# Reordering the Vector engine's steps in the general norm path: scaling, low-half splits and the sample columns

A Trainium2 kernel in raw Bass, reviewed for correctness before it was run.

## The reference

~~~python
import jax, jax.numpy as jnp
from jax import lax
import numpy as np
D_MODEL = 1024
BATCH = 1
SEQ = 512
DEPTH = 2
DEC_BATCH = 8
DEC_SEQ = 1
PAST_LEN = 4096
PAGE_SIZE = 128
CHUNK = 128
A_GROUPS = 4
D_A = D_MODEL // 2
A_GROUP_DIM = D_A // A_GROUPS
D_B = D_MODEL // 2
CONV_B_WIDTH = 3
D_C = D_MODEL // 2
CONV_C_WIDTH = 31
N_BRANCHES = 3
D_BR = D_MODEL // 2
D_IN = 2 * D_A + 3 * D_B + 2 * D_C + N_BRANCHES * D_MODEL
N_KEYS = 128
N_EXPERTS = N_KEYS * N_KEYS
PEER_HEADS = 8
PEER_TOPK = 16
D_KEY = 256
D_KEY_HALF = D_KEY // 2
PEER_BLOCK = 128
EPS = 1e-6
kernel_name = "gated_branch_chunkmlp_shortconv_conformer_peer_decode"
def rmsnorm(x, g):
    xf = x.astype(jnp.float32)
    y = xf * lax.rsqrt(jnp.mean(xf * xf, axis=-1, keepdims=True) + EPS)
    return (y * g.astype(jnp.float32)).astype(x.dtype)
def layernorm(x, g, b):
    xf = x.astype(jnp.float32)
    mu = jnp.mean(xf, axis=-1, keepdims=True)
    var = jnp.mean(jnp.square(xf - mu), axis=-1, keepdims=True)
    y = (xf - mu) * lax.rsqrt(var + EPS)
    return (y * g.astype(jnp.float32) + b.astype(jnp.float32)).astype(x.dtype)
def causal_dwconv(hist, z, w):
    width, ch = w.shape
    zz = jnp.concatenate([hist.astype(z.dtype), z], axis=1)
    y = lax.conv_general_dilated(zz, w[:, None, :].astype(z.dtype), window_strides=(1,), padding='VALID',
                                 dimension_numbers=('NWC', 'WIO', 'NWC'), feature_group_count=ch)
    return y, zz[:, -(width - 1):]
def chunk_spatial_gate(u, v, w_s, b_s):
    bsz, t, _ = v.shape
    pad = (-t) % CHUNK
    vp = jnp.pad(v, ((0, 0), (0, pad), (0, 0)))
    nc = vp.shape[1] // CHUNK
    vc = vp.reshape(bsz, nc, CHUNK, A_GROUPS, A_GROUP_DIM)
    mask = jnp.tril(jnp.ones((CHUNK, CHUNK), dtype=bool))
    w = jnp.where(mask[None], w_s, jnp.zeros_like(w_s)).astype(v.dtype)
    mixed = jnp.einsum('gts,bcsgd->bctgd', w, vc) + jnp.transpose(b_s).astype(v.dtype)[None, None, :, :, None]
    mixed = mixed.reshape(bsz, nc * CHUNK, D_A)[:, :t]
    return u * mixed
def peer(h, w_query, sub_keys, expert_u, expert_v):
    bsz, t, d = h.shape
    xf = h.reshape(bsz * t, d)
    n = xf.shape[0]
    pad = (-n) % PEER_BLOCK
    blocks = jnp.pad(xf, ((0, pad), (0, 0))).reshape(-1, PEER_BLOCK, d)
    def one_block(xb):
        q = (xb @ w_query).reshape(PEER_BLOCK, PEER_HEADS, 2, D_KEY_HALF)
        s = jnp.einsum('thpk,hpnk->thpn', q, sub_keys).astype(jnp.float32)
        s_top, i_top = lax.top_k(s, PEER_TOPK)
        cand = s_top[:, :, 0, :, None] + s_top[:, :, 1, None, :]
        cand_idx = i_top[:, :, 0, :, None] * N_KEYS + i_top[:, :, 1, None, :]
        cand = cand.reshape(PEER_BLOCK, PEER_HEADS, PEER_TOPK * PEER_TOPK)
        cand_idx = cand_idx.reshape(PEER_BLOCK, PEER_HEADS, PEER_TOPK * PEER_TOPK)
        best, pos = lax.top_k(cand, PEER_TOPK)
        idx = jnp.take_along_axis(cand_idx, pos, axis=-1)
        g = jax.nn.softmax(best, axis=-1)
        u = expert_u[idx]
        v = expert_v[idx]
        a = jax.nn.gelu(jnp.einsum('td,thkd->thk', xb, u))
        return jnp.einsum('thk,thkd->td', (g * a.astype(jnp.float32)).astype(v.dtype), v)
    out = lax.map(one_block, blocks).reshape(-1, d)[:n]
    return out.reshape(bsz, t, d).astype(h.dtype)
def trunk_layer(x, c, hist_b, hist_c, norm_g, ada_w, ada_b, w_in, ln_a_g, ln_a_b, w_spatial, b_spatial,
                conv_b_w, conv_c_w, conv_c_b, ln_c_g, ln_c_b, w_branch, w_out,
                peer_w_query, peer_sub_keys, peer_u, peer_v):
    bsz, t, d = x.shape
    mod = (jax.nn.silu(c) @ ada_w + ada_b)[:, None, :]
    shift1, scale1, gate1, shift2, scale2, gate2 = jnp.split(mod, 6, axis=-1)
    h = rmsnorm(x, norm_g[0]) * (1.0 + scale1) + shift1
    z = h @ w_in
    sizes = [D_A, D_A, D_B, D_B, D_B, D_C, D_C]
    cuts = [int(s) for s in np.cumsum(sizes)]
    ua, va, hb, bb, cb, ac, gc, zg = jnp.split(z, cuts, axis=-1)
    ua = jax.nn.gelu(ua)
    va = layernorm(jax.nn.gelu(va), ln_a_g, ln_a_b)
    ya = chunk_spatial_gate(ua, va, w_spatial, b_spatial)
    conv_in_b = cb * hb
    conv_out_b, new_hist_b = causal_dwconv(hist_b, conv_in_b, conv_b_w)
    yb = bb * conv_out_b
    glu = ac * jax.nn.sigmoid(gc)
    conv_out_c, new_hist_c = causal_dwconv(hist_c, glu, conv_c_w)
    yc = jax.nn.silu(layernorm(conv_out_c + conv_c_b, ln_c_g, ln_c_b))
    gates = jax.nn.sigmoid(zg).reshape(bsz, t, N_BRANCHES, d)
    merged = (gates[:, :, 0] * (ya @ w_branch[0]) + gates[:, :, 1] * (yb @ w_branch[1])
              + gates[:, :, 2] * (yc @ w_branch[2]))
    x = x + gate1 * (merged @ w_out)
    h2 = rmsnorm(x, norm_g[1]) * (1.0 + scale2) + shift2
    x = x + gate2 * peer(h2, peer_w_query, peer_sub_keys, peer_u, peer_v)
    return x, va, new_hist_b, new_hist_c
def setup_inputs(seed: int = 0) -> dict:
    key = jax.random.key(seed)
    ks = jax.random.split(key, 30)
    f32 = jnp.float32
    nrm = lambda k, shape, s: jax.random.normal(k, shape, f32) * s
    return {
        "x_prompt": nrm(ks[0], (BATCH, SEQ, D_MODEL), 1.0),
        "x_sample": nrm(ks[1], (DEC_BATCH, DEC_SEQ, D_MODEL), 1.0),
        "c_prompt": nrm(ks[2], (BATCH, D_MODEL), 1.0),
        "c_sample": nrm(ks[3], (DEC_BATCH, D_MODEL), 1.0),
        "state_conv_b": nrm(ks[4], (DEPTH, DEC_BATCH, CONV_B_WIDTH - 1, D_B), 0.5),
        "state_conv_c": nrm(ks[5], (DEPTH, DEC_BATCH, CONV_C_WIDTH - 1, D_C), 0.5),
        "norm_g": 1.0 + nrm(ks[6], (DEPTH, 2, D_MODEL), 0.1),
        "final_g": 1.0 + nrm(ks[7], (D_MODEL,), 0.1),
        "ada_w": nrm(ks[8], (DEPTH, D_MODEL, 6 * D_MODEL), 0.5 * D_MODEL ** -0.5),
        "ada_b": nrm(ks[9], (DEPTH, 6 * D_MODEL), 0.05),
        "w_in": nrm(ks[10], (DEPTH, D_MODEL, D_IN), D_MODEL ** -0.5),
        "ln_a_g": 1.0 + nrm(ks[11], (DEPTH, D_A), 0.1),
        "ln_a_b": nrm(ks[12], (DEPTH, D_A), 0.1),
        "w_spatial": nrm(ks[13], (DEPTH, A_GROUPS, CHUNK, CHUNK), CHUNK ** -0.5),
        "b_spatial": 1.0 + nrm(ks[14], (DEPTH, A_GROUPS, CHUNK), 0.1),
        "conv_b_w": nrm(ks[15], (DEPTH, CONV_B_WIDTH, D_B), CONV_B_WIDTH ** -0.5),
        "conv_c_w": nrm(ks[16], (DEPTH, CONV_C_WIDTH, D_C), CONV_C_WIDTH ** -0.5),
        "conv_c_b": nrm(ks[17], (DEPTH, D_C), 0.1),
        "ln_c_g": 1.0 + nrm(ks[18], (DEPTH, D_C), 0.1),
        "ln_c_b": nrm(ks[19], (DEPTH, D_C), 0.1),
        "w_branch": nrm(ks[20], (DEPTH, N_BRANCHES, D_BR, D_MODEL), D_BR ** -0.5),
        "w_out": nrm(ks[21], (DEPTH, D_MODEL, D_MODEL), D_MODEL ** -0.5),
        "peer_w_query": nrm(ks[22], (DEPTH, D_MODEL, PEER_HEADS * D_KEY), D_MODEL ** -0.5),
        "peer_sub_keys": nrm(ks[23], (DEPTH, PEER_HEADS, 2, N_KEYS, D_KEY_HALF), D_KEY_HALF ** -0.5),
        "peer_u": nrm(ks[24], (DEPTH, N_EXPERTS, D_MODEL), D_MODEL ** -0.5),
        "peer_v": nrm(ks[25], (DEPTH, N_EXPERTS, D_MODEL), PEER_HEADS ** -0.5),
    }
def reference(x_prompt, x_sample, c_prompt, c_sample, state_conv_b, state_conv_c,
              norm_g, final_g, ada_w, ada_b, w_in, ln_a_g, ln_a_b, w_spatial, b_spatial,
              conv_b_w, conv_c_w, conv_c_b, ln_c_g, ln_c_b, w_branch, w_out,
              peer_w_query, peer_sub_keys, peer_u, peer_v):
    bp = x_prompt.shape[0]
    xp, xs = x_prompt, x_sample
    zero_b = jnp.zeros((bp, CONV_B_WIDTH - 1, D_B), x_prompt.dtype)
    zero_c = jnp.zeros((bp, CONV_C_WIDTH - 1, D_C), x_prompt.dtype)
    v_s_list, hb_p_list, hb_s_list, hc_p_list, hc_s_list = [], [], [], [], []
    for l in range(DEPTH):
        lw = (norm_g[l], ada_w[l], ada_b[l], w_in[l], ln_a_g[l], ln_a_b[l], w_spatial[l], b_spatial[l],
              conv_b_w[l], conv_c_w[l], conv_c_b[l], ln_c_g[l], ln_c_b[l], w_branch[l], w_out[l],
              peer_w_query[l], peer_sub_keys[l], peer_u[l], peer_v[l])
        xp, _, hb_p, hc_p = trunk_layer(xp, c_prompt, zero_b, zero_c, *lw)
        xs, v_s, hb_s, hc_s = trunk_layer(xs, c_sample, state_conv_b[l], state_conv_c[l], *lw)
        v_s_list.append(v_s)
        hb_p_list.append(hb_p)
        hb_s_list.append(hb_s)
        hc_p_list.append(hc_p)
        hc_s_list.append(hc_s)
    y_prompt = rmsnorm(xp, final_g)
    y_sample = rmsnorm(xs, final_g)
    new_chunk_v_sample = jnp.stack(v_s_list)
    new_conv_b_prompt = jnp.stack(hb_p_list)
    new_conv_b_sample = jnp.stack(hb_s_list)
    new_conv_c_prompt = jnp.stack(hc_p_list)
    new_conv_c_sample = jnp.stack(hc_s_list)
    return (y_prompt, y_sample, new_chunk_v_sample, new_conv_b_prompt, new_conv_b_sample,
            new_conv_c_prompt, new_conv_c_sample)
_drawn_inputs = setup_inputs
def setup_inputs(seed=0):
    import zlib
    import numpy as np
    out = dict(_drawn_inputs(seed))
    spreads = {}
    factors = {'b_spatial': 2.833, 'ln_c_g': 2.865, 'ln_c_b': 3.403}
    for name, (base, spread) in spreads.items():
        noise = np.random.default_rng([zlib.crc32(name.encode()), seed]).standard_normal(out[name].shape)
        drawn = base * np.exp(spread * noise) if base else spread * noise
        out[name] = __import__('jax').numpy.asarray(drawn.astype(out[name].dtype))
    for name, factor in factors.items():
        out[name] = (out[name] * factor).astype(out[name].dtype)
    return out
~~~

## The kernel before

This version passed the check below.

Parts that the change does not touch are left out, as marked.

~~~python
from contextlib import ExitStack
import concourse.bass as bass
from concourse import mybir
F32 = mybir.dt.float32
F32R = mybir.dt.float32r
U32 = mybir.dt.uint32
ALU = mybir.AluOpType
ACT = mybir.ActivationFunctionType
AX_X = mybir.AxisListType.X
P = 128
D = 1024
KC = D // P
SEQ = 512
NS = 8
T = SEQ + NS
HT = T // 2
H1P = SEQ - HT
NC = 1 + NS
DEPTH = 2
BC = 4
WB, WC = 3, 31
EPS = 1e-6
NMOD = 6 * KC
HEADS, TOPK = 8, 16
HP = 2 * HEADS
NBLK = 128
ND = 392
GT = T - ND
RT_TOK, RT_N = 98, 4
ROUTED = RT_N + 1
PIECES = 11
GS = 7
GB = 28
GBN = ND // GB
NSUB = ND // GS
PICKS = HEADS * TOPK
ROWS = 5
NEG = -3.0e38
T_V, T_U, T_B, T_C, T_BB, T_BR, T_O, T_Q, T_EU, T_ED = 0, 4, 8, 16, 24, 28, 64, 72, 88, 216
NT = T_ED + NBLK
RAW_PER_SLOT = NT // 4
MIX, FIRST_UP = 5, HP // 4
MIXED = MIX * FIRST_UP
# ... lines 44 to 46 left out
BATCHES = NMOD // 4
FIRST_BATCHES = 2 * KC // 4
FIRST_ORDER = (2, 3, 0, 1)
OWN_PAIRS = (3, 5, 7, 9, 11, 13, T_BB + 1, T_BB + 3, *range(T_BR, T_BR + 16, 2))
GAP_1, GAP_2 = T_V + 1, T_O + KC
NEXT_PAIRS = (*range(T_BR + 25, T_O, 2), T_O, GAP_2)
TILE_STEP = {4 * FIRST_BATCHES + n: (0, w) for n, w in enumerate(w for w in OWN_PAIRS for _ in range(2))}
# ... lines 54 to 58 left out
RAW_TILES = [g for g in sorted(TILE_STEP) if TILE_STEP[g][1] != GAP_1]
GROUPS = 4
CW = P // GROUPS
# ... lines 62 to 72 left out
M_BR, M_O, M_Q, M_EU, M_ED = 28, 76, 84, 100, 228
NM = M_ED + NBLK
G_BR, G_O, G_Q, G_EU, G_ED = 24, 72, 80, 96, 224
NG = G_ED // 2
G_FROM = FIRST_UP + ROUTED * PIECES
G_ON = G_FROM + 1
G_END = G_ON + NSUB
# ... lines 80 to 89 left out
BB_TAPS = (4, 6, 6, 6)
BR_TAPS = ((7, 7, 3, 6, 2, 2, 7, 7, 7, 6, 2, 2), (7, 7, 3, 6, 2, 2, 6, 6, 5, 0, 0, 0), (0,) * 12)
SAMPLES_AT = ((0, 4), (0, 5), (0, 10), (0, 11))
assert sum(BB_TAPS) + sum(map(sum, BR_TAPS)) == BC * WC
FIRST_ADD, LAST_ADD = 8, 124
# ... lines 95 to 100 left out
BATCH = PICKS // 8
AHEAD = BATCH + BATCH // 2
PAR = {}
# ... lines 104 to 109 left out
NPAR = _at
# ... lines 111 to 126 left out
UPDATE_ORDER = (4, 5, 6, 7, 0, 1, 2, 3)
def build(nc, stream, x_t, c_t, final_g, ada_params, params, hist_b, hist_c, sub_keys,
          y_out, v_out, hb_p, hb_s, hc_p, hc_s):
    hidden_dram = nc.dram_tensor("hidden_dram", (P, NBLK, ND), F32).ap()
    gate_dram = nc.dram_tensor("gate_dram", (GBN // 2, P, NBLK // 4, 2, 4 * GB), F32).ap()
    hid_tok = nc.dram_tensor("hid_tok", (P, NBLK, GT), F32).ap()
# ... lines 133 to 135 left out
    with ExitStack() as ctx:
        def sb(stack, name, shape, dt=F32):
            return stack.enter_context(nc.sbuf_tensor(name, shape, dt))
        def sem(name):
            return ctx.enter_context(nc.semaphore(name))
# ... lines 141 to 261 left out
        pg = ctx.enter_context(nc.psum_tensor("pg", [P, 2, 2, 512], F32))
        pm = ctx.enter_context(nc.psum_tensor("pm", [P, 4, 512], F32))
# ... lines 264 to 347 left out
        PARTS = ((0, 0, HT, 0, HT), (1, 0, H1P, HT, SEQ))
# ... lines 349 to 692 left out
                        if b == 2 and step == 0:
                            act.wait_ge(c_norm, l + 1)
                            for c in range(BC):
                                own.do(act.activation(ys[:, 2, c, :], ys[:, 2, c, :], ACT.Silu,
                                                      bias=p_("ln_c_b")[:, c:c + 1], scale=p_("ln_c_g")[:, c:c + 1]))
                            own.settle()
                            act.sem_inc(src_ready, 1)
                    own.restart()
                merged_hi(range(6, KC))
                prepare_roots()
                for k in range(KC):
                    ada_before(l, T_O + k)
                    act.wait_ge(prod, l * NM + (M_O + k + 1))
                    split(l, 0, T_O + 4 + k)
                    ada_after(l, T_O + k)
                    act.wait_ge(x_mid, l * KC + (k + 1))
                    square(l, 1, k)
                std(l, 1, 1.0 / D)
                modulate(l, 1)
                ada_after(l, GAP_2)
                own.restart()
                act.wait_ge(keys_in, (l + 1) * 16)
                def take_scores(l, i, s):
                    act.wait_ge(s_prod, l * HP + i * 4 + (s + 1) + 1)
                    act.wait_ge(s_used, l * (HP + 2) + i * 4 + (s + 1))
                    b = 2 * (s % 2)
                    own.do(act.copy(score[0:RT_TOK, s % 2, 0:4, :], pm[0:RT_TOK, b, :].rearrange("p (t n) -> p t n", t=4)))
                    own.do(act.copy(score[:, s % 2, 4, :], pm[:, b + 1, 0:P]))
                    own.settle()
                    act.sem_inc(s_copied, 1)
                for p in range(MIXED):
                    i, s = divmod(p, MIX)
                    if s < 4:
                        act.wait_ge(s_prod, l * HP + i * 4 + (s - 1 if s >= 1 else 0) + 1)
                        read_product(l, M_Q + p + 1, p, lambda h, s=s: q_t[:, s % 2, h * HT:(h + 1) * HT], ACT.Copy)
                        act.sem_inc(q_ready, 1)
                    else:
                        act.wait_ge(hid_out[i], l * (NBLK // 4) * 32 + 1)
                        read_product(l, M_Q + p + 1, p, lambda h, i=i: hid[:, i, h * HT:(h + 1) * HT], ACT.Gelu_apprx_tanh)
                        act.sem_inc(hid_ready, 1)
                    split(l, 0, T_Q + 4 + p)
                    if s:
                        take_scores(l, i, s - 1)
                    if s == MIX - 1:
                        own.restart()
                def split_m(m):
                    act.wait_ge(raw_in[m % 4], (l * RAW_PER_SLOT + (1 + m // 4)) * 16)
                    act.copy(ring(True, m % 4), raw[:, m % 4]).then_inc(hi_ready, 1)
                def gated_hi(g):
                    act.wait_ge(gated, l * 32 + (g + 1))
                    own.link(act.copy(gated_parts(g)[0][:, :, :], group_in(g)[0][:, :, :]))
                    act.sem_inc(ghi_ready, 1)
                def load_group(g):
                    hid_to, gate_to = group_in(g)
                    act.sem_inc(passed, 1)
                    act.dma_start(hid_to[:, :, :], hidden_dram[:, 4 * g:4 * g + 4, :]).then_inc(down_in[g % 3], 16)
                    act.dma_start(gate_to.rearrange("p (b z) x -> p b (z x)", z=2), gate_dram.rearrange("b p g z x -> p g b (z x)")[:, g]
                                  ).then_inc(down_in[g % 3], 16)
                def take_gates(n):
                    m, k = divmod(n, GB // GS)
                    act.wait_ge(g_prod, l * NSUB + (n + 1) + 2)
                    if k == 0:
                        act.wait_ge(g_out[m % 2], (l * (GBN // 2) + m // 2) * 16 + 1)
                    own.link(act.copy(gates_of(n), gate_parts[:, :, 0, 0:GS]))
                    act.sem_inc(gate_hi_taken, 1)
                def one_hi(n):
                    act.wait_ge(one_j_ready, l * NSUB + (n + 1))
                    for t in range(GS):
                        own.do(act.activation(one_j[:, n % 2, 0, t, :], one_j[:, n % 2, 1, t, :].bitcast(F32), ACT.Copy,
                                              scale=g_hi[:, n * GS + t:n * GS + t + 1].bitcast(F32)))
                    own.settle()
                    act.sem_inc(one_hi_ready, 1)
                def store_gates(m):
                    act.wait_ge(g_free, l * NSUB + (m + 1) * (GB // GS) + 1)
                    act.sem_inc(passed, 1)
                    act.dma_start(gate_dram[m // 2][:, :, m % 2, :], gate_buf[:, m % 2].rearrange("p (g j) t -> p g (j t)", j=4)
                                  ).then_inc(g_out[m % 2], 16)
                for block in range(FIRST_UP, NBLK):
                    s = block % 4
                    if G_ON < block <= G_END:
                        take_gates(block - G_ON - 1)
                    if G_ON <= block < G_END - 1:
                        one_hi(block - G_ON + 1)
                    act.wait_ge(hid_out[s], (l * (NBLK // 4) + block // 4) * 32 + 1)
                    read_product(l, M_EU + block + 1, block, lambda h, s=s: hid[:, s, h * HT:(h + 1) * HT], ACT.Gelu_apprx_tanh)
                    act.sem_inc(hid_ready, 1)
                    split_m(T_EU + 4 + block)
                    if block < G_FROM:
                        t, k = divmod(block - FIRST_UP, PIECES)
                        if k == 7:
                            act.wait_ge(e_in, l * ROUTED + (t + 1))
                            own.link(act.activation(expo[:, :, :], expo[:, :, :], ACT.Exp)
                                     if t == 0 else act.activation(expo[0:RT_TOK], expo[0:RT_TOK], ACT.Exp))
                            act.sem_inc(e_out, 1)
                        if k == PIECES - 1 and t:
                            act.wait_ge(rt_prod, l * RT_N + t + 1)
                            own.link(act.copy(rt[:, :, (t - 1) * RT_TOK:t * RT_TOK],
                                              pm[:, 0, 0:3 * RT_TOK].rearrange("p (c t) -> p c t", c=3)))
                            act.sem_inc(rt_ready, 1)
                        if block == G_FROM - 1:
                            own.link(act.copy(g_hi[:, :], rt[:, 2, :]))
                            act.sem_inc(ghi_of_picks, 1)
                            one_hi(0)
                    if block - G_ON - 1 in range(GB // GS, NSUB + 1, GB // GS):
                        store_gates((block - G_ON - 1) // (GB // GS) - 1)
                    if block == G_END + 4:
                        for z in range(2):
                            act.wait_ge(g_out[z], (l + 1) * (16 * GBN // 2) + 1)
                        for s in range(4):
                            act.wait_ge(hid_out[s], (l * (NBLK // 4) + 2) * 32 + 1)
                        load_group(0)
                        load_group(1)
                    if block == NBLK - 5:
                        gated_hi(0)
                    if block % 8 == 7:
                        own.restart()
                for block in range(NBLK - 4 if l == DEPTH - 1 else NBLK - 1):
                    act.wait_ge(prod, l * NM + (M_ED + block + 1))
                    split_m(T_ED + 4 + block)
                    if block == 0:
                        for s in range(4):
                            act.wait_ge(hid_out[s], (l + 1) * (32 * NBLK // 4) + 1)
                        load_group(2)
                    if block % 4 == 0 and block // 4 + 3 < NBLK // 4:
                        act.wait_ge(g_ready, l * 32 + (block // 4 + 1))
                        load_group(block // 4 + 3)
                    if l + 1 < DEPTH and block in (NBLK - 8, NBLK - 4):
                        act.wait_ge(g_ready, l * 32 + (block // 4 + 1))
                        for n in range(2):
                            load_gap(l + 1, 2 * (block == NBLK - 4) + n)
                    if block % 4 == 1 and block // 4 + 1 < NBLK // 4:
                        gated_hi(block // 4 + 1)
                own.restart()
            prepare_roots()
            for n in range(KC):
                square(DEPTH, 0, n)
            std(DEPTH, 0, 1.0 / D)
        @block.vector
        def _(dve):
            own = Steps(dve, own_dve)
            tt = dve.tensor_tensor
            def split(l, m, s):
                dve.wait_ge(hi_ready, l * NT + m + 1)
                tt(ring(False, s), raw[:, s], ring(True, s).bitcast(F32), ALU.subtract).then_inc(lo_ready, 1)
            def take(l, m):
                dve.wait_ge(prod, l * NM + m)
            def release(g):
                own.settle()
                dve.sem_inc(pg_free[g % 2], 1)
            def spread(t, n, size):
                return t.unsqueeze(2).to_broadcast([t.shape[0], t.shape[1], n])
            def root(nth):
                for h in range(2):
                    dve.wait_ge(std_ready, nth * 2 + h + 1)
                    own.do(dve.reciprocal(rstd[:, h * HT:(h + 1) * HT], rstd[:, h * HT:(h + 1) * HT]))
                own.settle()
            def norm(l, w):
                at = 3 * KC * w
                nth = (l * 2 + w) * (KC + 1)
                def scaled(k):
                    dve.scalar_tensor_tensor(out=merged[:, k, 0:SEQ], in0=x[:, k, 0:SEQ], scalar=mod_scale[:, w, k, 0:1],
                                             in1=rstd[:, 0:SEQ], op0=ALU.mult, op1=ALU.mult).then_inc(nb_ready, 1)
                def low(k, n):
                    dve.wait_ge(hi_of_nb, nth + n)
                    dve.scalar_tensor_tensor(out=a_lo[:, k * T:k * T + SEQ], in0=merged[:, k, 0:SEQ], scalar=mod[:, at + k, 0:1],
                                             in1=a_hi[:, k * T:k * T + SEQ].bitcast(F32), op0=ALU.add, op1=ALU.subtract).then_inc(a_part, 1)
                of_samples = merged[:, :, SEQ:T]
                def scaled_samples():
                    own.link(tt(of_samples, x[:, :, SEQ:T], rstd[:, SEQ:T].unsqueeze(1).to_broadcast([P, KC, NS]), ALU.mult))
                    own.link(tt(of_samples, of_samples, mod_scale[:, w, :, 1:NC], ALU.mult))
                def shifted_samples():
                    own.link(tt(of_samples, of_samples, mod[:, at:at + KC, 1:NC], ALU.add))
                    dve.sem_inc(nb_ready, 1)
                def low_samples(n):
                    dve.wait_ge(hi_of_nb, nth + n)
                    own.link(tt(samples(a_lo), of_samples, samples(a_hi).bitcast(F32), ALU.subtract))
                if l == 0 and w == 0:
                    for k in range(4):
                        scaled(k)
                        if k:
                            split(l, k - 1, k - 1)
                    take_ada(2)
                    scaled(4)
                    low(0, 1)
                    split(l, 3, 3)
                    for k in range(1, 4):
                        low(k, k + 1)
                        scaled(k + 4)
                    scaled_samples()
                    take_ada(3)
                    shifted_samples()
                    low(4, 5)
                    low(5, 6)
                    low_samples(7)
                    low(6, 8)
                    low(7, 9)
                    return
                scaled(0)
                scaled_samples()
                shifted_samples()
                scaled(1)
                scaled(2)
                low_samples(2)
                for k in range(KC):
                    low(k, k + 2 if k else 1)
                    if k + 3 < KC:
                        scaled(k + 3)
            def add_square(l, base, n):
                dve.wait_ge(sq_ready, l * (2 * KC) + (base * KC + n + 1))
                group = next(g for g in sq_groups(l * 2 + base) if n in g)
                sum_ = square_of(l * 2 + base, group[0])
                own.link(tt(sum_, sum_, square_of(l * 2 + base, n), ALU.add))
                if n == group[-1]:
                    dve.sem_inc(sq_added, 1)
            def take_ada(b):
                layer, n = divmod(b, BATCHES)
                if b < FIRST_BATCHES:
                    n = FIRST_ORDER[b]
                dve.wait_ge(ada_prod, b + 1)
                own.link(tt(mod[:, 4 * n:4 * n + 4, :], ada_bank(b)[:, 0:4 * NC].rearrange("p (m c) -> p m c", c=NC),
                            spread(ada_par[:, layer, 4 * n:4 * n + 4], NC, 4), ALU.add))
                dve.sem_inc(mod_taken, 1)
            def ada_taken(l, w):
                for b in batches_at(l, w - 2):
                    take_ada(b)
            def scale_of(l, w):
                at = KC + 3 * KC * w
                own.link(dve.tensor_scalar(mod_scale[:, w], mod[:, at:at + KC, :], 1.0, None, ALU.add))
                own.link(tt(mod_scale[:, w], mod_scale[:, w], spread(ada_par[:, l, NMOD + w * KC:NMOD + (w + 1) * KC], NC, KC), ALU.mult))
            dve.wait_ge(consts, 1)
            dve.wait_ge(ada_par_in, 16)
            for l in range(DEPTH):
                if l == 0:
                    for n in range(1, KC):
                        add_square(l, 0, n)
                    take_ada(0)
                    root(0)
                    take_ada(1)
                    scale_of(l, 0)
                else:
                    split(l, 2, 2)
                    split(l, 3, 3)
                    root(l * 2)
                norm(l, 0)
                ada_taken(l, GAP_1 + 2)
                own.restart()
                for t in range(5):
                    dve.wait_ge(v_gelu, l * 5 + (t + 1))
                    own.link(dve.bn_stats(v_stat[:, t, :], v_tok[:, t, :]))
                    own.link(dve.bn_aggr(v_mv[:, t, :], v_stat[:, t, :]))
                dve.sem_inc(v_stats, 1)
                dve.wait_ge(par_in, (l + 1) * (16 * (1 + 2 * BC)))
                for s in range(4):
                    split(l, 4 + s, s)
                dve.wait_ge(v_std, l + 1)
                own.link(dve.reciprocal(v_rstd[:, :], v_rstd[:, :]))
                for c in range(BC):
                    ada_taken(l, T_U + c)
                    for t in ((0, 1), (2, 3), (4,), ())[c]:
                        own.do(dve.tensor_scalar(v_tok[:, t, :], v_tok[:, t, :], v_mv[:, t, 0:1], v_rstd[:, t:t + 1],
                                                 ALU.subtract, ALU.mult))
                    own.settle()
                    if c >= 2:
                        wide = p_(("ln_a_g", "ln_a_b")[c - 2]).unsqueeze(1).to_broadcast([P, 5, 512])
                        own.link(tt(v_tok[:, :, :], v_tok[:, :, :], wide, (ALU.mult, ALU.add)[c - 2]))
                    split(l, T_B + c, c)
                dve.sem_inc(v_ready, 1)
                def times_factor(l, n, c, wide, narrow, w, count):
                    dve.wait_ge(fac_ready, l * 8 + (count + 1))
                    take(l, n + 1)
                    g = n % 2
                    own.do(tt(wide[:, c, w - 1:w - 1 + HT], pg[:, g, 0, 0:HT], fac[:, c % 2, 0:HT], ALU.mult))
                    own.do(tt(wide[:, c, w - 1 + HT:w - 1 + SEQ], pg[:, g, 1, 0:H1P], fac[:, c % 2, HT:SEQ], ALU.mult))
                    own.do(tt(narrow[:, c, :, w - 1], pg[:, g, 1, H1P:HT], fac[:, c % 2, SEQ:T], ALU.mult))
                    release(g)
                    dve.sem_inc(fac_used, 1)
                dve.wait_ge(trunk_init, l + 1)
                for c in range(BC):
                    n = T_B + 2 * c
                    split(l, n + 4, 0 if c % 2 == 0 else 2)
                    times_factor(l, n + 1, c, cin, cin_s, WB, c)
                    ada_taken(l, n)
                    ada_taken(l, n + 1)
                    split(l, n + 5, 1 if c % 2 == 0 else 3)
                dve.sem_inc(cin_ready, 1)
                w_b = p_("conv_b").rearrange("p (c w) -> p c w", c=BC)
                def conv_b(c):
                    own.link(dve.tensor_scalar(ys[:, 0, c, 0:SEQ], cin[:, c, 0:SEQ], w_b[:, c, 0:1], None, ALU.mult))
                    for k in range(1, WB):
                        own.link(dve.scalar_tensor_tensor(out=ys[:, 0, c, 0:SEQ], in0=cin[:, c, k:k + SEQ], scalar=w_b[:, c, k:k + 1],
                                                          in1=ys[:, 0, c, 0:SEQ], op0=ALU.mult, op1=ALU.add))
                def conv_b_samples():
                    for c in range(BC):
                        own.do(tt(prod_s[:, c], cin_s[:, c], w_b[:, c, :].unsqueeze(1).to_broadcast([P, NS, WB]), ALU.mult))
                    own.settle()
                    for c in range(BC):
                        own.do(dve.tensor_reduce(ys[:, 0, c, SEQ:T], prod_s[:, c], AX_X, ALU.add))
                    own.settle()
                def mix(l, g, first):
                    dve.wait_ge(mix_prod, l * BC + (first + 1))
                    own.link(tt(mix_t[:, :].rearrange("p (c t) -> p c t", c=4), pm[:, g, :].rearrange("p (c t) -> p c t", c=4),
                                p_("b_s")[:, g * P:(g + 1) * P].unsqueeze(1).to_broadcast([P, 4, P]), ALU.add))
                    own.do(tt(ys[:, 1, g, 0:SEQ], mix_t[:, :], ys[:, 1, g, 0:SEQ], ALU.mult))
                    own.do(dve.tensor_scalar(tmp8[:, :], vs_t[:, g, :], p_("w_s00")[:, g:g + 1], p_("b_s")[:, g * P:g * P + 1],
                                             ALU.mult, ALU.add))
                    own.settle()
                    own.link(tt(ys[:, 1, g, SEQ:T], ys[:, 1, g, SEQ:T], tmp8[:, :], ALU.mult))
                dve.wait_ge(u_ready, l + 1)
                for c in range(BC):
                    n = T_C + 2 * c
                    split(l, n + 4, 0 if c % 2 == 0 else 2)
                    conv_b(c)
                    times_factor(l, n + 1, c, glu, glu_s, WC, 4 + c)
                    split(l, n + 5, 1 if c % 2 == 0 else 3)
                    if c == 1:
                        dve.wait_ge(vt_ready, l + 1)
                    if c >= 1:
                        mix(l, c, c - 1)
                    else:
                        conv_b_samples()
                dve.sem_inc(glu_ready, 1)
                mix(l, 0, 3)
                w_c = p_("conv_c").rearrange("p (c w) -> p c w", c=BC)
                taps = [(c, k) for c in range(BC) for k in range(WC)]
                def conv_c(n):
                    for c, k in [taps.pop(0) for _ in range(min(n, len(taps)))]:
                        if k == 0:
                            own.link(dve.tensor_scalar(ys[:, 2, c, 0:SEQ], glu[:, c, 0:SEQ], w_c[:, c, 0:1],
                                                       p_("conv_c_b")[:, c:c + 1], ALU.mult, ALU.add))
                        else:
                            own.link(dve.scalar_tensor_tensor(out=ys[:, 2, c, 0:SEQ], in0=glu[:, c, k:k + SEQ], scalar=w_c[:, c, k:k + 1],
                                                              in1=ys[:, 2, c, 0:SEQ], op0=ALU.mult, op1=ALU.add))
                def conv_c_samples(c):
                    own.link(tt(prod_c[:, :, :], glu_s[:, c], w_c[:, c, :].unsqueeze(1).to_broadcast([P, NS, WC]), ALU.mult))
                    own.link(dve.tensor_reduce(tmp8[:, :], prod_c[:, :, :], AX_X, ALU.add))
                    own.link(dve.tensor_scalar(ys[:, 2, c, SEQ:T], tmp8[:, :], p_("conv_c_b")[:, c:c + 1], None, ALU.add))
                for c in range(BC):
                    take(l, T_BB + c + 1)
                    ada_taken(l, T_BB + c)
                    for h in range(2):
                        s_ = slice(h * HT, (h + 1) * HT)
                        own.do(tt(ys[:, 0, c, s_], pg[:, c % 2, h, 0:HT], ys[:, 0, c, s_], ALU.mult))
                    release(c)
                    split(l, T_BB + 4 + c, c)
                    conv_c(BB_TAPS[c])
                dve.sem_inc(src_ready, 2)
                own.restart()
                def centre_c():
                    dve.wait_ge(c_sum, l + 1)
                    for h in range(2):
                        own.do(dve.tensor_scalar(mean[:, h * HT:(h + 1) * HT], pm[:, h, 0:HT], 1.0 / 512, None, ALU.mult))
                    own.settle()
                    for c in range(BC):
                        own.do(tt(ys[:, 2, c, :], ys[:, 2, c, :], mean[:, :], ALU.subtract))
                    own.settle()
                    dve.sem_inc(c_cent, 1)
                def root_of_c():
                    dve.wait_ge(c_std, l + 1)
                    own.link(dve.reciprocal(rstd[:, :], rstd[:, :]))
                def normalise_c():
                    for c in range(BC):
                        own.do(tt(ys[:, 2, c, :], ys[:, 2, c, :], rstd[:, :], ALU.mult))
                    own.settle()
                    dve.sem_inc(c_norm, 1)
                def merged_lo(ks):
                    for k in ks:
                        dve.wait_ge(mhi_ready, l * KC + (k + 1))
                        tt(a_lo[:, k * T:(k + 1) * T], merged[:, k, :], a_hi[:, k * T:(k + 1) * T].bitcast(F32), ALU.subtract
                           ).then_inc(mlo_ready, 1)
                dve.wait_ge(early_out, (l + 1) * (16 * (2 + BC)))
                for b in range(3):
                    for step in range(12):
                        n = T_BR + 12 * b + step
                        if not (step < 4 or 6 <= step < 10):
                            q = (step - 4) if step < 6 else step - 8
                            if b == 2 and q >= 2:
                                merged_lo(range(4) if q == 2 else range(4, 6))
                            for d in (2 * q, 2 * q + 1):
                                m = M_BR + 16 * b + (4 + d if d < 4 else 8 + d)
                                dve.wait_ge(sig_ready, l * 24 + (8 * b + d + 1))
                                take(l, m + 1)
                                for h in range(2):
                                    s_ = slice(h * HT, (h + 1) * HT)
                                    own.do(tt(merged[:, d, s_] if b == 0 else sig[:, d % 4, s_], pg[:, m % 2, h, 0:HT],
                                              sig[:, d % 4, s_], ALU.mult))
                                release(m)
                                if b == 0:
                                    dve.sem_inc(sig_used, 1)
                            for d in (2 * q, 2 * q + 1) if b else ():
                                own.link(tt(merged[:, d, :], merged[:, d, :], sig[:, d % 4, :], ALU.add))
                                dve.sem_inc(sig_used, 1)
                                if b == 2:
                                    dve.sem_inc(merged_ready, 1)
                        split(l, n + 4, step % 4)
                        ada_taken(l, n)
                        if step == 2:
                            dve.wait_ge(yhi_ready, l * 3 + (b + 1))
                            own.link(tt(y_lo[:, :, :], ys[:, b, :, :], y_hi[:, :, :].bitcast(F32), ALU.subtract))
                            dve.sem_inc(y_ready, 1)
                        conv_c(BR_TAPS[b][step])
                        if (b, step) in SAMPLES_AT:
                            conv_c_samples(SAMPLES_AT.index((b, step)))
                        if b == 1 and step == 8:
                            dve.sem_inc(conv_ready, 1)
                        if b == 1 and step == 9:
                            centre_c()
                        if b == 1 and step == 10:
# ... lines 1100 to 1626 left out
def _lay_out(i, np):
    L = DEPTH
# ... lines 1629 to 1679 left out
_OUTS = {
# ... lines 1681 to 1683 left out
def kernel(**inputs):
# ... lines 1685 to 1689 left out
    args = {k: nc.dram_tensor(k, a.shape, mybir.dt.from_np(a.dtype), kind="ExternalInput").ap() for k, a in arrays.items()}
    args |= {k: nc.dram_tensor(k, s, F32, kind="ExternalOutput").ap() for k, s in _OUTS.items()}
# ... lines 1692 to 1701 left out
~~~

## The change

The general path of `norm` feeds the split activations (`a_hi`, `a_lo`) to TensorE chunk by chunk. The change issues the low half of chunk 0 as soon as its high half is available, ahead of scaling chunks 1 and 2, so the first product can start sooner. The low half of the eight sample columns follows at once, and the remaining chunks run with scaling two chunks ahead of splitting. The special path for the first norm of layer 0 stays as it was.

~~~diff
--- before.py
+++ after.py
@@ -889,15 +889,16 @@
                     return
                 scaled(0)
                 scaled_samples()
                 shifted_samples()
+                low(0, 1)
+                low_samples(2)
                 scaled(1)
                 scaled(2)
-                low_samples(2)
-                for k in range(KC):
-                    low(k, k + 2 if k else 1)
-                    if k + 3 < KC:
-                        scaled(k + 3)
+                for k in range(1, KC):
+                    low(k, k + 2)
+                    if k + 2 < KC:
+                        scaled(k + 2)
             def add_square(l, base, n):
                 dve.wait_ge(sq_ready, l * (2 * KC) + (base * KC + n + 1))
                 group = next(g for g in sq_groups(l * 2 + base) if n in g)
                 sum_ = square_of(l * 2 + base, group[0])
~~~

## The check

The check is the build for the chip, then a run in the instruction-level simulator with its race detector on. The run must end, and the outputs must be finite and agree with the reference within bounds. The ways it can end:

A. it passes
B. a data race: two accesses to the same memory (SBUF, PSUM or DRAM) that nothing orders, a PSUM bank conflict among them
C. a semaphore race: a wait that different increments can meet, or an increment or clear that is not ordered with a wait and can change what the wait sees
D. deadlock or hang: instructions wait on each other for ever, whether the build finds the cycle, the simulator stops, or the run times out
E. NaN or inf turns up in an output or on the way
F. wrong values: finite, but they differ from the reference by more than the check allows
G. a read of memory that was never written or still holds another tile's data, or an access out of bounds
H. the build refuses the kernel: no space, an operand or instruction that the hardware rules do not allow, or a check of the builder such as low-precision accumulation
I. the chip stops the program with an error

## The review, before the run

The edited path runs for (l, w) = (0,1), (1,0) and (1,1). The (0,0) path returns earlier.

**Coverage of chunks.** `scaled` runs for 0, then 1 and 2, then `k + 2` for k = 1..5, which is 3..7. That is eight calls, each chunk once and in ascending order. `low` runs for 0, then 1..7. Each norm still adds 8 to `a_part` and 9 to `nb_ready`, so later bases such as `nth` do not shift.

**`nb_ready` / `hi_of_nb`.** The `nb_ready` order is still chunk 0, samples, chunk 1, 2, …, 7. The waits match it: chunk 0 is `nth+1`, samples `nth+2`, and chunk k is `nth+k+2`.
- Before `low(0, 1)` the Vector engine has posted 2.
- Before `low(1, 3)` it has posted 4.
- Before `low(3, 5)`, `scaled(3)` has posted 5. For k = 7 the wait is `nth+9`, and `scaled(7)` was posted after `low(5)`.

No cycle appears between the Vector engine and ScalarE, provided `modulate` (not shown) takes chunks in that order. The unchanged wait numbers imply that it does.

**`merged`.** `scaled(k)` writes `merged[:, k, 0:SEQ]` and `low` reads it. ScalarE sits between them through `nb_ready` and `hi_of_nb`, so the same-engine read is ordered. The sample columns go through `own.link`. Safe.

**Own-step counting.** Only `low_samples` moves among the linked steps, and `Steps` counts at issue. Safe.

**Shapes, dtypes, space.** Every instruction is unchanged, so no new build rule applies. The arithmetic is the same.

**`a_lo`, `a_hi` and `a_part`: the least trusted place.** `low(k)` writes only columns `k * T` to `k * T + SEQ` and ends with `.then_inc(a_part, 1)`. The sample columns of all eight chunks are written by `low_samples`, which increments nothing that TensorE could use. They become visible only through a later `a_part` increment from the same engine.

In the old order, `low_samples(2)` was linked, and so complete, before `low(0, 1)` raised `a_part` to base+1. It waited for the second high half before `low(0)` waited for the first, an odd order unless it was deliberate. Base+1 therefore meant that all 520 columns of chunk 0 were ready in both `a_lo` and `a_hi`.

Now base+1 is posted after only `hi_of_nb` = `nth+1`. At that moment two writes may be outstanding:
- ScalarE's write of the sample columns of `a_hi`, which is the increment to `nth+2`;
- the Vector engine's write of the sample columns of `a_lo`.

Only base+2, from `low(1, 3)`, covers both.

The consumer after w = 1 is the first query product. Its outputs are read as two halves of HT = 260 columns, and the second half is columns 260..519, which include samples 512..519. If TensorE goes chunk by chunk, waiting for `a_part` at base+k+1 and then multiplying both halves, its chunk-0 reads are unordered against both outstanding writes. Those bytes hold the split `merged` values from the output projection. They are finite and initialised, so a race report would come before any NaN.

**What could still save it.** The (0,0) path also posts `low(0)`..`low(5)` before `low_samples(7)`. The value product must therefore take the sample token tile late, at least in layer 0. If layer 1 shares that loop, (1,0) is safe. The query products have a different layout, with halves instead of token tiles. They would be safe with half 0 finished over all chunks before half 1, or with a first wait of base+2 or more. The TensorE code is not shown, so this stays open, but chunk-outer order is the natural way to overlap with the incoming chunks.

**Other failures.** A semaphore race is unlikely, because the visible `a_part` increments all come from the in-order Vector engine. A hang would need ScalarE to want more `nb_ready` than has been posted before a high half that the Vector engine waits for, such as above 2 before its first two, and nothing shown suggests that.

Chances: A 0.31, B 0.60, C 0.02, D 0.02, E 0.005, F 0.03, G 0.01, H 0.003, I 0.002.

Forecast: B.

## The result

The version failed with a data race.

~~~text
RaceCondition: Single-core race (core 0)
READ(a_hi) without proper synchronization with prior op WRITE(a_hi) which is Activation instruction #275, but this READ is only synchronized with Activation instructions through #274.
Prior Instruction I-4023 : ACT TensorCopy wait:S[nb_ready]>=11 out=[dt.float32r@a_hi_set+512:[[4160, 128], [520, 8], [1, 8]]] in=[dt.float32@merged_set+512:[[4160, 128], [520, 8], [1, 8]]]  update:S[hi_of_nb]++1
Current Instruction I-22794 :  PE Matmult out=[dt.float32@pg_set+512:[[2048, 128], [1, 260]]] in=[dt.float32r@a_hi_set+260:[[4160, 128], [1, 260]], dt.float32r@w_hi_set:[[4096, 128], [1, 128]]] start_tensor_calc=True stop_tensor_calc=False tile_size=(128, 128) tile_position=(0, 0) 
~~~

## The repair

A later version passed the same check. Against the failing version:

~~~diff
--- before.py
+++ after.py
@@ -884,20 +884,20 @@
                     low(4, 5)
                     low(5, 6)
                     low_samples(7)
                     low(6, 8)
                     low(7, 9)
                     return
                 scaled(0)
                 scaled_samples()
                 shifted_samples()
+                low_samples(2)
                 low(0, 1)
-                low_samples(2)
                 scaled(1)
                 scaled(2)
                 for k in range(1, KC):
                     low(k, k + 2)
                     if k + 2 < KC:
                         scaled(k + 2)
             def add_square(l, base, n):
                 dve.wait_ge(sq_ready, l * (2 * KC) + (base * KC + n + 1))
                 group = next(g for g in sq_groups(l * 2 + base) if n in g)
~~~

## Why

**The fault.** The change placed `low(0, 1)` ahead of `low_samples(2)` in the general path of `norm`. `low(0, 1)` ends with `.then_inc(a_part, 1)`, and this increment is, as far as the evidence shows, what tells TensorE that chunk 0 is ready. `low_samples` raises no semaphore that the shown code offers to TensorE. In the code shown, its work and the ScalarE work it waits for can become visible to TensorE through a later `a_part` increment, not through an earlier one.

**Which norm.** With `nth = (l * 2 + w) * (KC + 1)` and `KC` = 8, the thresholds of (0,0) run from 1 to 9 and those of (0,1) from 10 to 18. The prior instruction waits for `nb_ready` >= 11, which is `nth + 2` for (0,1). Its output, `a_hi_set+512` with 8 steps of 520 and 8 elements each, is the sample columns 512..519 of all eight chunks.

**Which read.** The matmul reads `a_hi_set+260`, 260 elements: columns 260..519 of chunk 0, its second half. It overlaps the write in 512..519. Its output at `pg_set+512` is the first 260 columns of `pg[:, 0, 1, :]`, and `start_tensor_calc=True` marks the first matmul of its group. This fits the first query product, since `M_Q` = 84 is even and `T_Q` = 72 falls on ring slot 0.

**Order of events in the failing version.**
1. The Vector engine runs `scaled(0)`, the sample steps and `shifted_samples()`, so `nb_ready` reaches 11.
2. ScalarE writes the high half of chunk 0 and raises `hi_of_nb` to 10. Its sample copy, number 275 in the message, will raise it to 11.
3. `low(0, 1)` waits only for 10, then posts the first `a_part` of this norm.
4. TensorE accepts that count and reads chunk 0, its second half with the sample columns included. Its knowledge of ScalarE ends at number 274, one short of the sample copy.

That 274 is the high copy of chunk 0, and that TensorE waited for just this first count, are inferences from the wait values and the two numbers. The message names neither.

The sample columns of `a_lo` had the same gap. `low_samples(2)` came after the first `a_part` increment on the same engine. The run stopped at the `a_hi` read, so no message shows this second half.

**The repair.** It swaps two lines, so that `low_samples(2)` precedes `low(0, 1)`. The Vector engine now waits for `hi_of_nb` >= 11 and issues the sample subtraction through `own.link` before it can raise `a_part`. The first `a_part` count therefore carries ScalarE's sample copy, and also the Vector engine's sample write to `a_lo`. The body of `Steps` is left out above. This cures the fault: the missing ordering is restored, which is the order the version before the change had between these two calls.

**Lines that have nothing to do with it.** `low(0, 1)` ahead of `scaled(1)` and `scaled(2)`, the loop `for k in range(1, KC)` and the `k + 2` lookahead all stay in the version that passed. The (0,0) path also posts early `low` calls before `low_samples(7)`, and it stands unchanged in passing versions.

**Not settled.** TensorE's loops and `modulate` are left out above. Whether (1,0) would also have raced is not shown, because the run stopped earlier. For (1,1), which feeds the same kind of query product, the same race is expected but not run. A first TensorE wait of one count more, in place of the swap, is not run either.

## On a chip

It could do harm on a chip: the Trainium skill's architecture overview says the engines run in parallel and that unsynchronised access to shared memory is a real hazard. By the code, TensorE could multiply stale sample columns of `a_hi` or `a_lo` and give finite wrong results for the sample tokens, with nothing in the code shown to flag it. How often the timing would lose is not shown.

## The review in hindsight

The review was right in letter, place and mechanism. The deciding step was to ask what the first `a_part` count stands for: "Now base+1 is posted after only `hi_of_nb` = `nth+1`." It then set that against the consumer's columns, 260..519, which include samples 512..519. The message shows exactly this read and a write one ScalarE instruction too late.

It also read the old order as evidence. `low_samples(2)` before `low(0, 1)`, waiting for the second high half before the first, was called "an odd order unless it was deliberate". The repair puts that order back.

The review left open whether TensorE takes chunk 0's second half on the first count. That code is left out above, and the forecast allowed for it. Its doubt about the (0,0) path was handled soundly: an early `low` there need not be safe in front of a product with another layout. It named both outstanding writes, of which the run confirms the one to `a_hi`. There is no real flaw in the argument.

## What to carry to other kernels

When steps are reordered around a semaphore increment, write down every write that the old position of that increment covered, and check that each is still covered. A step that signals nothing to the consumer is not covered by an increment issued before it. For a later increment on its engine, check that it can fire only after the step, and any other engine's work the consumer needs, has completed; order on one engine alone does not show that for another engine's work. Balanced totals of increments and waits do not show this. Compare the exact columns the consumer reads at its first count with the columns written by then.
